# A change to a kernel

A Trainium2 kernel in Tile for eight cores. Each change is traced through the code before it is run; then its result is given, and at the end why.

## The inputs

From the reference program:

~~~python
D_MODEL = 1024
BATCH = 1
SEQ = 256
DEPTH = 2
GRID_W = 64
CTX_LEN = 256
RMS_EPS = 1e-6
ROPE_BASE = 10000.0
N_MOD = 6
RET_HEADS = 4
RET_DK = 64
RET_DV = 128
RET_CHUNK = 128
CONV_WIDTH = 512
MLA_HEADS = 8
MLA_Q_RANK = 384
MLA_KV_RANK = 256
MLA_NOPE = 64
MLA_ROPE = 32
MLA_V = 64
ATTN_BLOCK = 128
N_BRANCH = 3
N_EXPERTS = 16
N_GROUPS = 4
EXPERTS_PER_GROUP = N_EXPERTS // N_GROUPS
TOP_K = 2
D_EXPERT = 512
IN_SIZES = (RET_HEADS * RET_DK, RET_HEADS * RET_DK, RET_HEADS * RET_DV, RET_HEADS * RET_DV,
            CONV_WIDTH, CONV_WIDTH, CONV_WIDTH, MLA_Q_RANK, MLA_KV_RANK, MLA_ROPE, N_BRANCH * D_MODEL)
IN_COLS = sum(IN_SIZES)
kernel_name = "hybrid_retention_conv_mla_moe_dit"
~~~

The reference program's inputs, by name, type and shape, before any split over the cores:

~~~text
x: bfloat16 [1, 256, 1024]
c: bfloat16 [1, 1024]
ctx: bfloat16 [1, 256, 1024]
c_ctx: bfloat16 [1024]
w_ada: bfloat16 [2, 1024, 6144]
b_ada: bfloat16 [2, 6144]
norm1: bfloat16 [2, 1024]
norm2: bfloat16 [2, 1024]
w_in: bfloat16 [2, 1024, 6816]
ret_decay: bfloat16 [2, 2, 4]
ret_gn: bfloat16 [2, 512]
w_ret_o: bfloat16 [2, 512, 1024]
conv_w: bfloat16 [2, 512, 3]
w_conv_o: bfloat16 [2, 512, 1024]
mla_q_norm: bfloat16 [2, 384]
w_uq: bfloat16 [2, 384, 768]
mla_kv_norm: bfloat16 [2, 256]
w_ukv: bfloat16 [2, 256, 1024]
w_mla_o: bfloat16 [2, 512, 1024]
w_out: bfloat16 [2, 1024, 1024]
w_router: bfloat16 [1024, 16]
router_bias: bfloat16 [16]
w1: bfloat16 [2, 16, 1024, 512]
w3: bfloat16 [2, 16, 1024, 512]
w2: bfloat16 [2, 16, 512, 1024]
final_norm: bfloat16 [1024]
~~~

## The kernel

This version passes the check below. Parts that the changes do not touch are left out, as marked.

~~~python
import numpy as np
import concourse.bass as bass
from concourse import mybir
F32 = mybir.dt.float32
BF = mybir.dt.bfloat16
F16 = mybir.dt.float16
OP = mybir.AluOpType
AF = mybir.ActivationFunctionType
AX = mybir.AxisListType
EPS = 1e-6
SLOTS = (128, 96)
GROUPS = [list(range(8))]
ALL = ("core_a", "core_b", "hbm")
def dump(nc, name, ap):
    pass
def input_shard_spec():
    return {
        "w_ada": (None, None, ALL),
        "b_ada": (None, ALL),
        "w1": (None, ALL, None, None),
        "w3": (None, ALL, None, None),
        "w2": (None, ALL, None, None),
    }
def _rope_pair(ang):
    c = np.concatenate([np.cos(ang), np.cos(ang)], -1)
    s = np.concatenate([-np.sin(ang), np.sin(ang)], -1)
    return c, s
# ... lines 28 to 48 left out
def kernel(tc, ins, outs):
    nc = tc.nc
    V, S, G, T = nc.vector, nc.scalar, nc.gpsimd, nc.tensor
# ... lines 52 to 65 left out
    sl_np = np.concatenate([u_np, np.ones((128, 1, 128)), np.tile(tt_, (128, 1))[:, None], d_np], axis=1)
# ... lines 67 to 74 left out
    def after(inst, prev):
        tc.add_manual_dep(inst.ins, prev.ins.name, mybir.DependencyInfo(mybir.DependencyClass.Sync, mybir.DependencyReason.DATA),
                          reason="paced load")
    paced = []
    pace = [3]
    def load(out, in_, depth=None, gate=None):
        i = nc.sync.dma_start(out=out, in_=in_)
        depth = depth or pace[0]
        if len(paced) >= depth:
            after(i, paced[-depth])
        if gate is not None:
            after(i, gate)
        paced.append(i)
        return i
    def exchange(out, in_, **pat):
        with tc.collective(replica_groups=GROUPS, shared_outs=[out], sems=1) as cc:
            (recv,) = cc.sems
            inc = cc.remote_dma_broadcast_einops(out, in_, remote_sem=recv, **pat)
            cc.wait_inc(recv, inc, acquire=[out])
    def exchange_parts(parts, **pat):
        with tc.collective(replica_groups=GROUPS, shared_outs=[o for p in parts for o, _ in p], sems=len(parts)) as cc:
            incs = [sum(cc.remote_dma_broadcast_einops(o, i, remote_sem=sem, **pat) for o, i in p) for p, sem in zip(parts, cc.sems)]
            for p, sem, inc in zip(parts, cc.sems, incs):
                cc.wait_inc(sem, inc, acquire=[o for o, _ in p])
    from contextlib import ExitStack
    with ExitStack() as es:
        es.enter_context(tc.manual_schedule(engines={mybir.EngineType.SP}))
        cpool = es.enter_context(tc.sbuf_pool(name="const", bufs=1))
        wpool = es.enter_context(tc.sbuf_pool(name="wts", bufs=1))
        moep = es.enter_context(tc.sbuf_pool(name="moe", bufs=4))
        apool = es.enter_context(tc.sbuf_pool(name="act", bufs=1))
        tp = es.enter_context(tc.sbuf_pool(name="tmp", bufs=2))
        psb = es.enter_context(tc.psum_pool(name="psb", bufs=5))
        pst = es.enter_context(tc.psum_pool(name="pst", bufs=2))
        pss = es.enter_context(tc.psum_pool(name="pss", bufs=1))
        def big():
            return psb.tile([128, 512], F32, name="big")
        def trp():
            return pst.tile([128, 1024], BF, name="trp")
        def trh():
            return pst.tile([128, 1024], F16, name="trp")
        def small():
            return pss.tile([128, 512], F32, name="small")
        vrow = cpool.tile([28, 128], BF, name="vrow")
# ... lines 119 to 121 left out
        eye = cpool.tile([128, 128], F32, name="eye")
        nc.sync.dma_start(out=eye[:], in_=id_d[:, :])
        wada = [None, None]
        def load_ada(l, gate=None, free=False):
            wada[l] = wpool.tile([128, 8, 768], BF, name="wada", tag="wada")
            src = ins["w_ada"][l].rearrange("(k p) c -> p k c", p=128)
            for q in range(4):
                load(wada[l][:, 2 * q:2 * q + 2, :], src[:, 2 * q:2 * q + 2, :], gate=gate if q == 0 else None, depth=99 if free else 3)
        xt = apool.tile([128, 4, 1024], BF, name="xt", tag="bufA")
# ... lines 131 to 133 left out
        nrow = cpool.tile([56, 128], BF, name="nrow")
# ... lines 135 to 138 left out
        W = [dict(), dict()]
        def load_in(l, gate=None):
            w = W[l]
            wi = ins["w_in"][l].rearrange("(k p) c -> p k c", p=128)
            w["lat"] = wpool.tile([128, 8, 128], BF, name="wlat", tag="wlat")
            w["kv"] = wpool.tile([128, 8, 192], BF, name="wkv", tag="wkv")
            w["qg"] = wpool.tile([128, 8, 192], BF, name="wqg", tag="wqg")
            w["conv"] = wpool.tile([128, 8, 3, 128], BF, name="wconv", tag="wconv")
            load(w["lat"][:], wi[:, :, bass.ds(pid * 128 + 3072, 128)], gate=gate)
            load(w["kv"][:, :, 0:64], wi[:, :, bass.ds(hd_ * 64 + 256, 64)])
            load(w["kv"][:, :, 64:192], wi[:, :, bass.ds(hd_ * 128 + 512, 128)])
            load(w["qg"][:, :, 0:64], wi[:, :, bass.ds(hd_ * 64, 64)])
            load(w["qg"][:, :, 64:192], wi[:, :, bass.ds(hd_ * 128 + 1024, 128)])
        def load_conv(l, bs=(2, 1, 0), gate=None):
            w = W[l]
            wi = ins["w_in"][l].rearrange("(k p) c -> p k c", p=128)
            for b in bs:
                load(w["conv"][:, :, b, :], wi[:, :, bass.ds(hd_ * 128 + (1536 + 512 * b), 128)], gate=gate)
        def load_mid(l):
            w = W[l]
            w["uq"] = wpool.tile([128, 3, 192], BF, name="wuq", tag="wuq")
            w["ukv"] = wpool.tile([128, 2, 256], BF, name="wukv", tag="wukv")
            load(w["uq"][:], ins["w_uq"][l].rearrange("(k p) c -> p k c", p=128)[:, :, bass.ds(hd_ * 192, 192)])
            load(w["ukv"][:], ins["w_ukv"][l].rearrange("(k p) c -> p k c", p=128)[:, :, bass.ds(hd_ * 256, 256)])
            w["cw"] = wpool.tile([128, 3], BF, name="cw", tag="cw", bufs=2)
            w["gn"] = wpool.tile([128, 128], BF, name="gnr", tag="gnr")
            load(w["gn"][:], ins["ret_gn"][l][bass.ds(hd_ * 128, 128)].partition_broadcast(128))
            load(w["cw"][:], ins["conv_w"][l][bass.ds(hd_ * 128, 128), :])
        def load_gate(l, gate=None):
            w = W[l]
            wi = ins["w_in"][l].rearrange("(k p) c -> p k c", p=128)
            w["gate"] = wpool.tile([128, 8, 3, 128], BF, name="wgate", tag="wgate")
            for b in range(3):
                load(w["gate"][:, :, b, :], wi[:, :, bass.ds(pid * 128 + (3744 + 1024 * b), 128)], gate=gate if b == 0 else None)
        def load_bo(l, gate=None):
            w = W[l]
            w["bo"] = wpool.tile([128, 3, 4, 128], BF, name="wbo", tag="wbo")
            for b, nm in enumerate(("w_ret_o", "w_conv_o", "w_mla_o")):
                load(w["bo"][:, b], ins[nm][l].rearrange("(k p) c -> p k c", p=128)[:, :, bass.ds(pid * 128, 128)], gate=gate if b == 0 else None)
        def load_out(l, gate=None):
            W[l]["out"] = wpool.tile([128, 8, 1024], BF, name="wout", tag="wout")
            for q in range(8):
                load(W[l]["out"][:, q], ins["w_out"][l].rearrange("(k p) c -> p k c", p=128)[:, q], gate=gate if q == 0 else None)
        def load_moe(l, gate=None):
            W[l]["w1"], W[l]["w3"] = [], []
            for e in range(2):
                for nm in ("w1", "w3"):
                    t = moep.tile([128, 8, 512], BF, name="moew", tag="moew")
                    for q in range(4):
                        load(t[:, 2 * q:2 * q + 2], ins[nm][l, e].rearrange("(k p) c -> p k c", p=128)[:, 2 * q:2 * q + 2],
                             gate=gate if q == 0 else None)
                    W[l][nm].append(t)
        def load_w2(l, gate=None):
            t = wpool.tile([128, 2, 4, 1024], BF, name="w2", tag="wout")
            for e in range(2):
                for q in range(4):
                    load(t[:, e, q], ins["w2"][l, e].rearrange("(k p) c -> p k c", p=128)[:, q], gate=gate if e + q == 0 else None)
            W[l]["w2"] = t
        rd = cpool.tile([128, 2, 2], BF, name="rd")
        nc.scalar.dma_start(out=rd[:], in_=ins["ret_decay"][:, :, bass.ds(hd_, 1)].rearrange("l d o -> l (d o)").partition_broadcast(128))
        tdt = cpool.tile([128, 4, 2, 128], F16, name="tdt")
        load(tdt[:], dt_d[bass.ds(half, 1)].rearrange("o p a t c -> (o p) a t c"))
        late = {}
        def load_rest(gate):
            load_in(0, gate=gate)
            tst = cpool.tile([128, 256], F32, name="tst")
            load(tst[:], st_d[:, :])
            thf = cpool.tile([128, 512], F32, name="thf")
            load(thf[:], hf_d[bass.ds(half, 1)].rearrange("o p c -> (o p) c"))
            load_mid(0)
            load_conv(0, bs=(2, 1))
            late.update(tst=tst, thf=thf)
        def load_rest2(gate):
# ... lines 212 to 214 left out
            wr = cpool.tile([128, 8, 16], BF, name="wr")
            load(wr[:], ins["w_router"].rearrange("(k p) e -> p k e", p=128))
            rb = cpool.tile([128, 16], BF, name="rb")
            load(rb[:], ins["router_bias"][:].partition_broadcast(128))
            xo = apool.tile([64, 1024], BF, name="xo", tag="f2b")
            load(xo[0:32, :], ins["x"][0][bass.ds(pid * 32, 32), :])
            load(xo[32:64, :], ins["ctx"][0][bass.ds(pid * 32, 32), :])
            tsl = cpool.tile([128, 6, 128], F16, name="tsl")
            load(tsl[:], sl_d[:, :, :])
            tsel = cpool.tile([16, 6, 128], F32, name="tsel")
            load(tsel[:], se_d[:, :, :])
            return wr, rb, xo, tsl, tsel
        idb = cpool.tile([128, 128], BF, name="idb")
        V.tensor_copy(idb[:], eye[:])
        idh = cpool.tile([128, 128], F16, name="idh")
        V.tensor_copy(idh[:], eye[:])
        onesb = cpool.tile([128, 128], F16, name="onesb")
        V.memset(onesb[:], 1.0)
        zero = cpool.tile([128, 128], F16, name="zero")
        V.memset(zero[:], 0.0)
        mhalf = cpool.tile([128, 1], F32, name="mhalf")
# ... lines 236 to 238 left out
        for l in range(2):
            rgs.append(cpool.tile([128, 8], F32, name=f"rgs{l}"))
            rt8.append(cpool.tile([128, 8], F32, name=f"rt8_{l}"))
            V.memset(rgs[l][:], -1e30)
            V.memset(rt8[l][:], -2e30)
        def rsqrt_of(out, in_, scale, eps, affine=True):
            p, n = out.shape[0], out.shape[1]
            if affine:
                xx = tp.tile([128, 64], F32, name="rsq_x", tag="rsq_x")[:p, :n]
                V.tensor_scalar(xx, in_, scale, eps, OP.mult, OP.add)
            else:
                xx = in_
            return G.tensor_tensor(out, xx, mhalf[:p, 0:1].to_broadcast([p, n]), OP.pow)
        def warm(n, prev, lhs=None, rhs=None):
            t = big()
            for i in range(n):
                mm = T.matmul(t[:], lhsT=idh[:] if lhs is None else lhs, rhs=tsl[:, 0:4].rearrange("p a b -> p (a b)") if rhs is None else rhs,
                              start=True, stop=True)
                if i == 0 and prev is not None:
                    after(mm, prev)
        mods = [None, None]
        DER = [dict(), dict()]
        def ada(l):
# ... lines 262 to 267 left out
            mm = cpool.tile([128, 6, 2], F32, name=f"modmine{l}")
# ... lines 269 to 271 left out
            mods[l] = cpool.tile([128, 8, 12], F32, name=f"mods{l}")
            return mm_op, lambda: exchange(mods[l][:], mm[:].rearrange("p j s -> p (j s)"), repeat="R p f -> S p R f")
        def derive(l, gate=None):
            mv = mods[l][:].rearrange("p r (j s) -> p (r j) s", s=2)
            d = DER[l]
            for nm, idx, nrm in (("s1", 1, 0), ("s4", 4, 16)):
                d[nm] = cpool.tile([128, 8, 2], F32, name=f"{nm}_{l}")
                i = V.scalar_tensor_tensor(d[nm][:], mv[:, 8 * idx:8 * idx + 8, :], 1.0,
                                       nT[:, nrm + 8 * l:nrm + 8 * l + 8].unsqueeze(2).to_broadcast([128, 8, 2]),
                                       OP.add, OP.mult)
                if gate is not None:
                    after(i, gate)
            d["m2"] = cpool.tile([128, 8, 2], F32, name=f"m2_{l}")
            i = V.tensor_scalar(d["m2"][:], mv[:, 16:24, :], 0.5, None, OP.mult)
            if gate is not None:
                after(i, gate)
            d["b0"], d["b3"], d["m5"] = mv[:, 0:8, :], mv[:, 24:32, :], mv[:, 40:48, :]
        rb5 = cpool.tile([128, 16], F32, name="rb5")
        def router_weights(l, gate=None):
            d = DER[l]
            NS = 2 - l
            d["wr"] = cpool.tile([128, 8, 2, 16], F32, name="wr2", tag="wr2")
# ... lines 294 to 296 left out
            wrf = cpool.tile([128, 8, 16], F32, name="wrf", tag="wrf")
# ... lines 298 to 305 left out
            KK = (4, 2)[l]
            bt = small()
            T.matmul(bt[0:16, 0:128], lhsT=d["b3"].rearrange("p k s -> p (k s)"), rhs=eye[:], start=True, stop=True)
            b3t = tp.tile([16, 128], F32, name="b3t", tag="b3t", bufs=1)
            S.activation(b3t[:], bt[0:16, 0:128], AF.Copy)
            d["cb"] = cpool.tile([64, 16], F32, name="cb", tag="cb")
            V.tensor_copy(d["cb"][0:32 * NS], cp[0:32 * NS, 0:16])
            return b3t
        def shift_rows(l, b3t):
            d = DER[l]
            KK = (4, 2)[l]
            bp = big()
            for kk in range(KK):
                T.matmul(bp[:, 128 * kk:128 * kk + 128], lhsT=tsel[:, 4 * l + kk, :], rhs=b3t[:], start=True, stop=True)
            d["b3row"] = cpool.tile([128, 512], F16, name="b3row", tag="b3row")
            S.activation(d["b3row"][:, 0:128 * KK], bp[:, 0:128 * KK], AF.Copy)
        hT = apool.tile([128, 8, 2, 258], F16, name="hT", tag="hT")
        G.memset(hT[:, :, :, 0:1], 0.0)
        G.memset(hT[:, :, :, 257:258], 0.0)
        junk4 = apool.tile([128, 4, 1024], BF, name="junk4", tag="bufB")
        xss = cpool.tile([128, 4], F32, name="xss")
        xrs = cpool.tile([128, 4], F32, name="xrs")
# ... lines 328 to 335 left out
        vT = cpool.tile([128, 28], F32, name="vT")
        V.tensor_copy(vT[:], vps[:, 0:28])
        nT = cpool.tile([128, 50], F32, name="nT")
        sct = cpool.tile([128, 16], F32, name="sct")
        S.activation(sct[:], vT[:, 0:16], AF.Tanh, scale=0.5)
        V.scalar_tensor_tensor(sct[:], sct[:], 1.0, vT[:, 0:16], OP.add, OP.mult)
        scb = cpool.tile([128, 2, 2, 8], F16, name="scb")
# ... lines 343 to 347 left out
        ps = big()
        for t in range(4):
            T.matmul(ps[:, 128 * t:128 * t + 128], lhsT=xrs[:, t:t + 1].to_broadcast([128, 128]), rhs=eye[:], start=True, stop=True)
        rrow = apool.tile([128, 512], F32, name="rrow", tag="f2a")
        S.activation(rrow[:], ps[:], AF.Copy)
        xs0 = wpool.tile([128, 8, 512], F32, name="xs0", tag="wout")
# ... lines 354 to 366 left out
        nab = cpool.tile([128, 4], F32, name="nab")
        rdf = cpool.tile([128, 4], F32, name="rdf")
        lg = cpool.tile([128, 4], F32, name="lg")
# ... lines 370 to 376 left out
        def decay_mask(l, gate):
            dm = cpool.tile([128, 4, 128], F16, name=f"dm{l}")
            e1 = tp.tile([128, 2, 128], F32, name="dm_b", tag="cu", bufs=1)
            e2 = tp.tile([128, 2, 128], F32, name="dm_c", tag="cy", bufs=1)
# ... lines 381 to 384 left out
            a1 = tp.tile([128, 2, 128], F32, name="dm_a", tag="pxs", bufs=1)
# ... lines 386 to 392 left out
        LO_POOL = (0, 1, 2, 4)
        hlo = apool.tile([128, 8, 2, 258], F16, name="hlo", tag="xhT")
# ... lines 395 to 409 left out
        lsc = cpool.tile([128, 2, 8], F32, name="lsc")
        lsel = cpool.tile([128, 2, 1], F32, name="lsel")
# ... lines 412 to 415 left out
        def rope(out1, src, c_t, s_t, sel, shape):
            t1 = tp.tile([128, 128], F32, name="rope_t", tag="rope_t")
            t2 = tp.tile([128, 128], F32, name="rope_u", tag="rope_u")
# ... lines 419 to 428 left out
        def sel16(v, i):
            return v.rearrange("p g (a two e) -> p g a two e", two=2, e=8)[:, :, :, i, :]
        def sel64(v, i):
            return v[:, :, 32 * i:32 * i + 32]
        for l in range(2):
            w = W[l]
            d = DER[l]
            NS = 2 if l == 0 else 1
            SL = SLOTS[l]
            TQ = NS * 128
            TT = NS * 256
            TW = NS * 32
            HP = l == 0
            hs = [hT, hlo] if HP else [hT]
            NT = len(hs)
            PE_ORDER = tc.manual_schedule(engines={mybir.EngineType.PE})
            PE_ORDER.__enter__()
            hos = [apool.tile([128, 8, 2, 130], F16, name="hown", tag=("hown", "bufB")[u]) for u in range(NT)]
            def own_half(u, kk, eng):
                eng.tensor_copy(hos[u][:, kk].rearrange("p k s t -> p (k s) t"),
                                hs[u][:, kk].rearrange("p k s t -> p (k s) t")[:, :, bass.ds(half * 128, 130)])
# ... lines 450 to 463 left out
            latm = apool.tile([128, 2, 512], F16, name="latm", tag="latm")
            VA_ORDER = tc.manual_schedule(engines={mybir.EngineType.DVE, mybir.EngineType.Activation})
            VA_ORDER.__enter__()
            lsq = tp.tile([128, 512], F16, name="lsq", tag="pe")
# ... lines 468 to 475 left out
            lss = tp.tile([128, 4], F32, name="lss", tag="lss")
# ... lines 477 to 480 left out
            lats = [apool.tile([128, 8, 2, 256], F16, name="lat", tag="bufA")]
            if HP:
# ... lines 483 to 485 left out
                lats.append(wpool.tile([128, 8, 2, 256], F16, name="latlo", tag="wada"))
# ... lines 487 to 495 left out
            lsa = tp.tile([128, 8, 4], F32, name="lsa", tag="lsa")
            kvm = apool.tile([128, 2, 192], F16, name="kvm", tag="kvm")
            kvs = apool.tile([128, 2, 2, 192], F16, name="kvs", tag="kvs")
            kva = wpool.tile([128, 8, 2, 192], F16, name="kva", tag="wout")
            pairs_v = pskv[:, 0:384].rearrange("p (s c) -> p s c", s=2)
            with tc.collective(replica_groups=GROUPS, shared_outs=[lsa[:], kva[:]] + [t[:] for t in lats], sems=3) as cc:
# ... lines 502 to 509 left out
                POOL_ORDER = tc.manual_schedule(engines={mybir.EngineType.Pool})
# ... lines 511 to 514 left out
                mrs = tp.tile([128, 6], F32, name="mrs", tag="mrs")
                mrt = tp.tile([128, 6], F32, name="mrt", tag="mrt")
# ... lines 517 to 522 left out
                cwf = cpool.tile([128, 3], F32, name="cwf", tag="cwf")
                after(G.tensor_copy(cwf[:], w["cw"][:]), lss_op)
                w["cwf"] = cwf
                rq = apool.tile([128, NS, 64], F16, name="rq", tag="rq")
                psq = big()
                def qg_part(s):
                    for k in range(8):
                        for q in range(NT):
                            T.matmul(psq[:, 192 * s:192 * s + 192], lhsT=hos[q][:, k, s, 1:129], rhs=w["qg"][:, k, :],
                                     start=(k == 0 and q == 0), stop=(k == 7 and q == NT - 1))
                sg = apool.tile([128, NS, 128], F32, name="sg", tag="sg")
                def qg_heads():
                    v = psq[:, 0:192 * NS].rearrange("p (t c) -> p t c", t=NS)
                    rope([rq[:, 0:1, :]], v[:, 0:1, 0:64], thf[:, 256:320].unsqueeze(1), thf[:, 320:384].unsqueeze(1), sel64, (1, 64))
                    if NS == 2:
                        V.tensor_copy(rq[:, 1, :], v[:, 1, 0:64])
                def sg_heads():
                    v = psq[:, 0:192 * NS].rearrange("p (t c) -> p t c", t=NS)
                    S.activation(sg[:], v[:, :, 64:192], AF.Tanh, scale=0.5)
                    V.scalar_tensor_tensor(sg[:], sg[:], 1.0, v[:, :, 64:192], OP.add, OP.mult)
                nt = 4 + NS
                kq = apool.tile([64, 6, 128], F16, name="kq", tag="kq")
                def kq_turn():
                    tps = trh()
                    for t in range(4):
                        T.transpose(tps[0:64, 128 * t:128 * t + 128], kvs[:, t % 2, t // 2, 0:64], idh[:])
                    for s in range(NS):
                        T.transpose(tps[0:64, 512 + 128 * s:640 + 128 * s], rq[:, s, :], idh[:])
                    if NS == 2:
                        S.activation(kq[:, 0:nt, :].rearrange("p t c -> p (t c)"), tps[0:64, 0:128 * nt], AF.Copy)
                    else:
                        V.tensor_copy(kq[:, 0:nt, :].rearrange("p t c -> p (t c)"), tps[0:64, 0:128 * nt])
# ... lines 555 to 558 left out
                zrc = apool.tile([128, 2, TQ], F16, name="zrc", tag="zrc")
                cps = {}
                def conv_proj(b):
                    ps = big()
                    for k in range(8):
                        for q in range(NT):
                            T.matmul(ps[:, 0:NS * 130], lhsT=w["conv"][:, k, b, :], rhs=hos[q][:, k, 0:NS, :].rearrange("p s t -> p (s t)"),
                                     start=(k == 0 and q == 0), stop=(k == 7 and q == NT - 1))
                    cps[b] = ps[:, 0:NS * 130].rearrange("p (s t) -> p s t", s=NS)
                gt = apool.tile([128, 3, TT], F16, name="gt", tag="gt")
                gps = {}
                def gate_proj(b, k0=0, k1=8):
                    if k0 == 0:
                        gps[b] = big()
                    for k in range(k0, k1):
                        T.matmul(gps[b][:, 0:TT], lhsT=w["gate"][:, k, b, :], rhs=hT[:, k, 0:NS, 1:257], start=(k == 0), stop=(k == 7))
                    if k1 == 8:
                        S.activation(gt[:, b, :], gps[b][:, 0:TT], AF.Tanh, scale=0.5)
                cu = tp.tile([128, NS, 130], F32, name="cu", tag="cu", bufs=1)
                def conv_u():
                    V.tensor_tensor(cu[:], cps[1], pxs[:], OP.mult)
                def conv_z():
                    cy = tp.tile([128, NS, 128], F32, name="cy", tag="cy", bufs=1)
                    V.tensor_scalar(cy[:], cu[:, :, 0:128], w["cwf"][:, 0:1], None, OP.mult)
                    V.scalar_tensor_tensor(cy[:], cu[:, :, 1:129], w["cwf"][:, 1:2], cy[:], OP.mult, OP.add)
                    V.scalar_tensor_tensor(cy[:], cu[:, :, 2:130], w["cwf"][:, 2:3], cy[:], OP.mult, OP.add)
                    V.tensor_tensor(zrc[:, 1, :].rearrange("p (s t) -> p s t", s=NS), cy[:], cps[0][:, :, 1:129], OP.mult)
                conv_proj(2)
                pxs = tp.tile([128, NS, 130], F32, name="pxs", tag="pxs", bufs=1)
# ... lines 588 to 594 left out
            for u in range(NT):
                qo = apool.tile([128, 3, NS, 128], F16, name="qo", tag=f"qo{u}")
# ... lines 597 to 599 left out
            if l == 0:
                pace[0] = 99
                wr, rb, xo, tsl, tsel = load_rest2(lsa_in)
            load_out(l, gate=lsa_in)
            pace[0] = 3
            G.tensor_copy(kvs[:].rearrange("p h s c -> p h (s c)"), kva[:, bass.ds(hd_ * 2, 2)].rearrange("p h s c -> p h (s c)"))
            G.tensor_tensor(sg[:], sg[:], w["gn"][:].unsqueeze(1).to_broadcast([128, NS, 128]), OP.mult)
            kv2 = [apool.tile([128, 4, 2, 3, 64], F16, name="kv2", tag=f"kv2_{u}") for u in range(NT)]
# ... lines 608 to 626 left out
            qv = ps[:, 0:192 * NS].rearrange("p (g c) -> p g c", c=96)
            sps = small()
            for t in range(4):
                for u in range(NT):
                    T.matmul(sps[:, 32 * t:32 + 32 * t], lhsT=lats[u][0:32, 5, t // 2, 128 * (t % 2):128 * (t % 2) + 128],
                             rhs=idh[0:32, 0:32], start=(u == 0), stop=(u == NT - 1))
            if l == 0:
                load_ada(1)
            load_moe(l)
# ... lines 636 to 642 left out
            def q_heads(u):
                qT = apool.tile([96, 2 * NS, 128], F16, name="qT", tag=f"qT{u}")
                tps = trh()
                for g in range(2 * NS):
                    T.transpose(tps[0:96, 128 * g:128 * g + 128], qm2[u][:, g, :], idh[:])
                V.tensor_copy(qT[:].rearrange("p g c -> p (g c)"), tps[0:96, 0:256 * NS])
                qTs.append(qT)
            q32 = tp.tile([128, 2 * NS, 96], F32, name="q32", tag="q32", bufs=1)
            qm2 = [apool.tile([128, 2 * NS, 96], F16, name="qm", tag=f"qm{u}") for u in range(NT)]
            def kv_evac(u):
                ps = kvp[u]
                for t in range(2):
                    pv = ps[:, 256 * t:256 * t + 256].rearrange("p (h b c) -> p h b c", h=2, b=2)
                    tt = 2 * u + t
                    S.activation(kv2[0][:, tt, :, 0::2, :], pv, AF.Copy, scale=mrs[:, tt:tt + 1])
                    if HP:
                        for bb in range(2):
                            V.scalar_tensor_tensor(kv2[1][:, tt, :, 2 * bb, :], pv[:, :, bb, :], mrs[:, tt:tt + 1],
                                                   kv2[0][:, tt, :, 2 * bb, :], OP.mult, OP.subtract)
            kv_evac(0)
            if HP:
                for s in range(NS):
                    S.activation(q32[:, 2 * s:2 * s + 2, :], qv[:, 2 * s:2 * s + 2, :], AF.Copy, scale=mrs[:, 4 + s:5 + s])
                rope([q32[:, :, 64:96]], q32[:, :, 64:96], *qr_t, sel16, (2 * NS, 32))
                S.activation(qm2[0][:], q32[:], AF.Copy)
                G.tensor_tensor(qm2[1][:], q32[:], qm2[0][:], OP.subtract)
                r32 = tp.tile([128, 4, 32], F32, name="r32", tag="r32")
# ... lines 670 to 685 left out
            am = apool.tile([128, 6, 128], F16, name="am", tag="am")
            def ret_scores():
                ps = big()
                for t in range(4):
                    T.matmul(ps[:, 128 * t:128 * t + 128], lhsT=kq[:, t, :], rhs=kq[:, 4, :], start=True, stop=True)
                V.tensor_tensor(am[:, 0:4, :].rearrange("p t c -> p (t c)"), ps[:],
                                dmask[l][:].rearrange("p t c -> p (t c)"), OP.mult)
                if NS == 2:
                    ps = big()
                    for t in range(2):
                        T.matmul(ps[:, 128 * t:128 * t + 128], lhsT=kq[:, 2 + t, :], rhs=kq[:, 5, :], start=True, stop=True)
                    V.tensor_tensor(am[:, 4:6, :].rearrange("p t c -> p (t c)"), ps[:, 0:256],
                                    dmask[l][:, 0:2, :].rearrange("p t c -> p (t c)"), OP.mult)
            def k_heads(u):
                kT = apool.tile([96, 2, 512], F16, name="kT", tag=("b2a", "kT1")[u])
                tps = trh()
                for h in range(2):
                    for t in range(4):
                        T.transpose(tps[0:96, 512 * h + 128 * t:512 * h + 128 * t + 128],
                                    kv2[u][:, t, h].rearrange("p a c -> p (a c)")[:, 0:96], idh[:])
                    if h == 0:
                        V.tensor_copy(kT[:, 0, :], tps[0:96, 0:512])
                    else:
                        S.activation(kT[:, 1, :], tps[0:96, 512:1024], AF.Copy)
                kTs.append(kT)
# ... lines 711 to 722 left out
            zt = apool.tile([128, NS, 128], F16, name="zt", tag="zt")
            def ret_out():
# ... lines 725 to 730 left out
                yss = tp.tile([128, 2], F32, name="yss", tag="yss")
                yrs = tp.tile([128, 2], F32, name="yrs", tag="yrs")
                for s in range(NS):
                    junk = tp.tile([128, 128], BF, name="yjunk", tag="yjunk")
# ... lines 735 to 741 left out
            PQ = [(0, 0), (0, 1), (1, 0)] if HP else [(0, 0)]
            zm = apool.tile([128, TQ], F16, name="zm", tag="zm")
            ops = small()
            om = tp.tile([128, NS, 128], F16, name="om", tag="om")
# ... lines 746 to 748 left out
            def scores(i):
# ... lines 750 to 755 left out
                mx = tp.tile([128, 4], F32, name="mx", tag="mx", bufs=4)
                V.tensor_reduce(mx[:, 1:2], ps[:, 0:nk], AX.X, OP.max, negate=True)
                pe = tp.tile([128, 512], F16, name="pe", tag="pe")
# ... lines 759 to 761 left out
            def weigh(i):
                s, h = pairs[i]
                mx, pe, nk, k0 = soft[i]
                tps = trh()
                for t in range(nk // 128):
                    T.transpose(tps[:, 128 * t:128 * t + 128], pe[:, 128 * t:128 * t + 128], idh[:])
                pT = tp.tile([128, 512], F16, name="pT", tag="pT")
                V.tensor_copy(pT[:, 0:nk], tps[:, 0:nk])
                soft[i] = (mx, pT, nk, k0)
            def values(i):
                s, h = pairs[i]
                mx, pT, nk, k0 = soft[i]
                oc = 128 * s + 64 * h
                for t in range(nk // 128):
                    for u in range(NT):
                        T.matmul(ops[:, oc:oc + 64], lhsT=pT[:, 128 * t:128 * t + 128], rhs=kv2[u][:, k0 // 128 + t, h, 2, :],
                                 start=(t == 0 and u == 0), stop=(t == nk // 128 - 1 and u == NT - 1))
                om_ops.append(V.tensor_scalar(om[:, s, 64 * h:64 * h + 64], ops[:, oc:oc + 64], mx[:, 3:4], None, OP.mult))
            def om_turn():
                tps = trh()
                for s in range(NS):
                    T.transpose(tps[:, 128 * s:128 * s + 128], om[:, s, :], idh[:])
                return V.tensor_copy(zm[:], tps[:, 0:TQ])
# ... lines 785 to 807 left out
            zrca = apool.tile([128, 8, 2, TQ], F16, name="zrca", tag="bufB")
            zma = apool.tile([128, 8, TQ], F16, name="zma", tag="bufA")
            ZX = tc.collective(replica_groups=GROUPS, shared_outs=[zrca[:], zma[:]], sems=2)
# ... lines 811 to 834 left out
            if l == 0:
                x_own = apool.tile([128, 8, 64], F32, name="x_own", tag="x_own", bufs=2)
# ... lines 837 to 843 left out
            def branch(b):
                ps = big()
                for h in range(4):
                    src = zrca[:, 2 * h:2 * h + 2, b, :] if b < 2 else zma[:, 2 * h:2 * h + 2, :]
                    mm = T.matmul(ps[:, 0:TT], lhsT=w["bo"][:, b, h, :],
                             rhs=src.rearrange("p f (s t) -> p s f t", s=NS) if NS == 2 else src,
                             start=(h == 0), stop=(h == 3))
                last_mm[0] = mm
                return ps
            macc = apool.tile([128, TT], F32, name="macc", tag="f2a")
            m1 = apool.tile([128, TT], F32, name="m1", tag="f2b")
            mb = apool.tile([128, TT], F16, name="mb", tag="mb")
# ... lines 856 to 869 left out
            mo = apool.tile([128, 8, TW], F16, name="mo", tag="mo")
# ... lines 871 to 880 left out
            def per_tok(v):
                if NS == 2:
                    return v.rearrange("p k s -> p (k s)").unsqueeze(2).to_broadcast([128, 2 * v.shape[1], 32])
                return v[:, :, 0:1].to_broadcast([128, v.shape[1], 32])
            def ks(v):
                return v.rearrange("p k (s a) -> p (k s) a", s=NS) if NS == 2 else v
            xm = apool.tile([128, 8, TW], F32, name="xm", tag="xm")
            HALVES = (slice(0, 4), slice(4, 8))
# ... lines 889 to 891 left out
            NQ = 128 // TW
            KK = 8 // NQ
            dump(nc, f"xm{l}", xm[:])
            def row_rstd(xin, groups=1, bcast=False):
                sq = tp.tile([128, 8, 64], F16, name="sq", tag="sq", bufs=1)
# ... lines 897 to 899 left out
                P = TW * groups
# ... lines 901 to 903 left out
                rs = tp.tile([128, 1], F32, name="rs", tag="rs")
# ... lines 905 to 911 left out
            PE_ORDER = tc.manual_schedule(engines={mybir.EngineType.PE})
            PE_ORDER.__enter__()
            def clear(t):
                return T.matmul(t[:, 0:4 * SL], lhsT=zero[:], rhs=tsl[:, 0:4].rearrange("p a b -> p (a b)")[:, 0:4 * SL], start=True, stop=False)
# ... lines 916 to 920 left out
            h2 = apool.tile([128, KK, NQ, TW], F16, name="h2", tag="h2")
# ... lines 922 to 931 left out
            h2k = apool.tile([128, KK, 128], F16, name="h2k", tag="qT0")
            V.scalar_tensor_tensor(h2k[:].rearrange("p k f -> p (k f)"), tps[:, 0:128 * KK], rs[:, 0:1], d["b3row"][:, 0:128 * KK], OP.mult, OP.add)
            h2a = apool.tile([128, 8, KK, 128], F16, name="h2a", tag="xhT")
            N = TW
            lg2 = tp.tile([128, 16], F32, name="lg2", tag="lg2")
            V.scalar_tensor_tensor(lg2[:N], lgt[0:N, 0:16], rs[0:N, 0:1], d["cb"][0:N], OP.mult, OP.add)
            sco = tp.tile([128, 16], F32, name="sco", tag="sco")
            bia = tp.tile([128, 16], F32, name="bia", tag="bia")
# ... lines 940 to 942 left out
            prs = tp.tile([128, 4, 6], F32, name="prs", tag="prs")
# ... lines 944 to 950 left out
            gr2 = tp.tile([128, 8], F32, name="gr2", tag="gr2")
            V.match_replace(gr2[:N], t8[:N], gs[:N], 1e30)
            pen = tp.tile([128, 4], F32, name="pen", tag="pen")
            V.tensor_scalar(pen[:N], gr2[:N, 0:4], 1e29, 10.0, OP.subtract, OP.mult)
            msk = tp.tile([128, 16], F32, name="msk", tag="msk")
            V.tensor_tensor(msk[:N].rearrange("p (g e) -> p g e", g=4), b4, pen[:N].unsqueeze(2).to_broadcast([N, 4, 4]), OP.min)
            t8b = tp.tile([128, 8], F32, name="t8b", tag="t8b")
            V.max(t8b[:N], msk[:N])
            V.memset(t8b[:N, 2:8], -2e30)
            mr = tp.tile([128, 16], F32, name="mr", tag="mr")
            V.match_replace(mr[:N], t8b[:N], msk[:N], 1e30)
            den = tp.tile([128, 2], F32, name="den", tag="den")
            V.scalar_tensor_tensor(mr[:N], mr[:N], 1e29, sco[:N], OP.is_ge, OP.mult, accum_out=den[:N, 0:1])
            V.reciprocal(den[:N, 1:2], den[:N, 0:1])
            gw = tp.tile([128, 16], F16, name="gw", tag="gw")
            gw_op = V.tensor_scalar(gw[:N], mr[:N], den[:N, 1:2], None, OP.mult)
            dump(nc, f"gw{l}", gw[:N])
            gall = tp.tile([128, 8, 16], F16, name="gall", tag="gall")
            ga = tp.tile([128, 8, 2], F16, name="ga", tag="ga")
# ... lines 970 to 980 left out
            mk = tp.tile([128, 8, 2], F16, name="mk", tag="mk")
# ... lines 982 to 988 left out
            pos = tp.tile([128, 8, 2], F32, name="pos", tag="pos")
            warm(2, V.tensor_scalar(pos[:], mk[:], -4096.0, 4096.0, OP.mult, OP.add))
            V.tensor_tensor(pos[:], pos[:], pp[:, 0:16].rearrange("p (r e) -> p r e", e=2), OP.add)
            mall = tp.tile([128, 8, 16], F16, name="mall", tag="mall")
            V.tensor_scalar(mall[0:TW], gall[0:TW], 0.0, None, OP.is_gt)
            V.tensor_copy(ga[0:TW], gall[0:TW, :, bass.ds(pid * 2, 2)])
            cnt = tp.tile([1, 1], I32, name="cnt", tag="cnt")
            def count_slots():
                for r in range(8):
                    T.matmul(pp[0:32, 64:80], lhsT=tsl[0:TW, 2, 0:32], rhs=mall[0:TW, r, :], start=(r == 0), stop=(r == 7))
                V.tensor_reduce(cnt[:], pp[0:1, 64:80], AX.X, OP.max)
            fs = apool.tile([128, 8, TT], F16, name="fs", tag="bufB")
            ENG = [mybir.EngineType.PE, mybir.EngineType.Activation, mybir.EngineType.DVE, mybir.EngineType.Pool, mybir.EngineType.SP]
            def expert_pass(base):
                if base:
                    pb_ = tp.tile([128, 8, 2], F32, name="pos_b", tag="pos_b")
                    V.tensor_scalar(pb_[:], pos[:], -float(base), None, OP.add)
                else:
                    pb_ = pos
                pg = apool.tile([128, 2, 2048], F16, name="pg", tag="bufA")
                P = pg[:, 0, :].rearrange("p (r e c) -> p r e c", r=8, e=2)
                hg = pg[:, 1, :].rearrange("p (k e c) -> p k e c", k=8, e=2)
                pk = [big() for _ in range(4)] if base else pk0
                def place(k):
                    return pk[k // 2][:, 2 * SL * (k % 2):2 * SL * (k % 2) + 2 * SL]
                if base:
                    for t in pk:
                        clear(t)
                for r in range(8):
                    for e in range(2):
                        (G if r in (2, 4, 6) and e and not base else V).tensor_scalar(P[:, r, e, 0:SL], tsl[:, 3, 0:SL], pb_[:, r, e:e + 1], None, OP.is_equal)
                    for kk in range(KK):
                        for q in range(NQ):
                            rows = slice(TW * q, TW * q + TW)
                            T.matmul(place(q * KK + kk), lhsT=h2a[rows, r, kk, :], rhs=P[rows, r, :, 0:SL], start=False,
                                     stop=(r == 7 and (q * KK + kk) % 2 == 1))
                for k in range(4):
                    src = pk[k][:, 0:4 * SL].rearrange("p (k e c) -> p k e c", e=2, k=2)
                    if k % 2 == 0:
                        S.activation(hg[:, 2 * k:2 * k + 2, :, 0:SL], src, AF.Copy)
                    else:
                        V.tensor_copy(hg[:, 2 * k:2 * k + 2, :, 0:SL], src)
                if not base:
                    count_slots()
                gp = small()
                for e2 in range(2):
                    for r in range(8):
                        T.matmul(gp[0:SL, e2:e2 + 1], lhsT=P[0:TW, r, e2, 0:SL], rhs=ga[0:TW, r, e2:e2 + 1], start=(r == 0), stop=(r == 7))
                gsl = tp.tile([128, 2], F32, name="gsl", tag="gsl")
                V.tensor_scalar(gsl[0:SL], gp[0:SL, 0:2], 0.5, None, OP.mult)
                PT = apool.tile([128, 2, TT], F16, name="PT", tag="b2b")
                tps = trh()
                for e2 in range(2):
                    for r in range(8):
                        T.transpose(tps[0:SL, TT * e2 + TW * r:TT * e2 + TW * r + TW], P[0:TW, r, e2, 0:SL], idh[0:TW, 0:TW])
                S.activation(PT[0:SL].rearrange("p e t -> p (e t)"), tps[0:SL, 0:2 * TT], AF.Copy)
                hid = apool.tile([128, 2, 4, 128], F16, name="hid", tag="b2a")
                fsl = apool.tile([128, 2, 1024], F16, name="fsl", tag="hown")
                for e in range(2):
                    pa, pb = big(), big()
                    if e == 0:
                        for t in (pa, pb):
                            clear(t)
                        for k in range(8):
                            for m in range(4):
                                for t, nm in ((pa, "w1"), (pb, "w3")):
                                    T.matmul(t[:, SL * m:SL * m + SL], lhsT=w[nm][e][:, k, 128 * m:128 * m + 128],
                                             rhs=hg[:, k, e, 0:SL], start=False, stop=(k == 7 and m == 3))
                    else:
                        for t, nm in ((pa, "w1"), (pb, "w3")):
                            for m in range(4):
                                for k in range(8):
                                    T.matmul(t[:, SL * m:SL * m + SL], lhsT=w[nm][e][:, k, 128 * m:128 * m + 128],
                                             rhs=hg[:, k, e, 0:SL], start=(k == 0), stop=(k == 7))
                    sa = tp.tile([128, 512], F16, name="sa", tag="pe")
                    S.activation(sa[:, 0:4 * SL], pa[:, 0:4 * SL], AF.Tanh, scale=0.5)
                    V.scalar_tensor_tensor(sa[:, 0:4 * SL], sa[:, 0:4 * SL], 1.0, pa[:, 0:4 * SL], OP.add, OP.mult)
                    first[0] = V.tensor_tensor(hid[:, e, :, 0:SL], sa[:, 0:4 * SL].rearrange("p (m c) -> p m c", m=4),
                                    pb[:, 0:4 * SL].rearrange("p (m c) -> p m c", m=4), OP.mult)
                for e in range(2):
                    for hh in range(2):
                        ps = big()
                        for m in range(4):
                            T.matmul(ps[0:SL, :], lhsT=hid[:, e, m, 0:SL], rhs=w["w2"][:, e, m, 512 * hh:512 * hh + 512],
                                     start=(m == 0), stop=(m == 3))
                        if hh == 0:
                            S.activation(fsl[0:SL, e, 0:512], ps[0:SL, :], AF.Copy, scale=gsl[0:SL, e:e + 1])
                        else:
                            V.tensor_scalar(fsl[0:SL, e, 512:1024], ps[0:SL, :], gsl[0:SL, e:e + 1], None, OP.mult)
                for c in range(8):
                    ps = big()
                    for e in range(2):
                        pass_mm[0] = T.matmul(ps[:, 0:TT], lhsT=fsl[0:SL, e, 128 * c:128 * c + 128], rhs=PT[0:SL, e, :], start=(e == 0), stop=(e == 1))
                    if base > SL:
                        V.tensor_tensor(fs[:, c, :], ps[:, 0:TT], fs[:, c, :], OP.add)
                    elif c % 2 == 0:
                        S.activation(fs[:, c, :], ps[:, 0:TT], AF.Copy)
                    else:
                        V.tensor_copy(fs[:, c, :], ps[:, 0:TT])
            first, pass_mm = [None], [None]
            expert_pass(0)
            PE_ORDER.__exit__(None, None, None)
            over = nc.values_load(cnt[0:1, 0:1], engines=ENG, min_val=0, max_val=512)
            pass_done, pass_end = first[0], pass_mm[0]
            if l == 0:
# ... lines 1094 to 1097 left out
                derive(1, gate=pass_done)
            def send(fr):
                exchange_parts([[(fr[:, pc], fs[:, 2 * pc:2 * pc + 2, :]) for pc in range(2 * hf, 2 * hf + 2)] for hf in range(2)],
                               rearrange="R p c (S t) -> S p R c t")
            def sum_up(fr):
                sums = [big(), big()]
                for hf in range(2):
                    for r in range(8):
                        T.matmul(sums[hf][:, 0:4 * TW].rearrange("p (a c t) -> p a c t", a=2, c=2), lhsT=idh[:], rhs=fr[:, 2 * hf:2 * hf + 2, r],
                                 start=(r == 0), stop=(r == 7))
                return sums
            def add_f(out, fr):
                sums = sum_up(fr)
                if out is not xm and l == 0:
                    warm(3, None)
                for hf in range(2):
                    kk = slice(4 * hf, 4 * hf + 4)
                    t = out[:, kk, :] if out is not xm else tp.tile([128, 4, TW], F32, name="fadd", tag="pxs", bufs=1)[:]
                    i = V.tensor_tensor(ks(t), ks(sums[hf][:, 0:4 * TW].rearrange("p (k c) -> p k c", k=4)), per_tok(d["m5"][:, kk]), OP.mult)
                    V.tensor_tensor(out[:, kk, :], t, xm[:, kk, :], OP.add)
                return i
            xnew = apool.tile([128, 8, TW], F32, name="xnew", tag="x_own", bufs=2)
            fr = apool.tile([128, 4, 8, 2, TW], F16, name="fr", tag="hT")
            send(fr)
            def more_passes(base):
                if base < TT:
                    with tc.If(over > base):
                        expert_pass(base)
                        more_passes(base + SL)
            def overflow():
                expert_pass(SL)
                more_passes(2 * SL)
                fr2 = apool.tile([128, 4, 8, 2, TW], F16, name="fr2", tag="bufA")
                send(fr2)
                add_f(xm, fr2)
            if l == 0:
                with tc.If(over > SL):
                    overflow()
                PE_ORDER = tc.manual_schedule(engines={mybir.EngineType.PE})
# ... lines 1137 to 1140 left out
                PE_END = PE_ORDER
# ... lines 1142 to 1144 left out
                xs = apool.tile([128, 8, TW], F32, name="xs", tag="f2a")
                V.tensor_tensor(ks(xs[:]), ks(xnew[:]), per_tok(d1["s1"][:]), OP.mult)
                h1 = apool.tile([128, 8, TW], F16, name="h1", tag="h2")
# ... lines 1148 to 1152 left out
                hT = apool.tile([128, 8, 2, 258], F16, name="hT", tag="hT")
# ... lines 1154 to 1159 left out
            else:
                def final(xnew):
                    PE_ORDER = tc.manual_schedule(engines={mybir.EngineType.PE})
                    PE_ORDER.__enter__()
                    warm(6, pass_mm[0])
                    add_f(xnew, fr)
                    xs = apool.tile([128, 8, TW], F16, name="xs", tag="f2a")
                    V.tensor_tensor(xs[:], xnew[:], nT[:, 32:40].unsqueeze(2).to_broadcast([128, 8, TW]), OP.mult)
                    rs = row_rstd(xnew[:])
                    tps = trh()
                    for k in range(8):
                        T.transpose(tps[0:32, 128 * k:128 * k + 128], xs[:, k, :], idh[:])
                    oo = apool.tile([32, 2, 512], BF, name="oo", tag="f2b")
                    S.activation(oo[:, 0], tps[0:32, 0:512], AF.Copy, scale=rs[0:32])
                    V.tensor_scalar(oo[:, 1], tps[0:32, 512:1024], rs[0:32], None, OP.mult)
                    oall = [apool.tile([32, 8, 512], BF, name="oall", tag="bufA"), wpool.tile([32, 8, 512], BF, name="oall", tag="wada")]
# ... lines 1176 to 1180 left out
                with tc.If(over > SL):
                    overflow()
                    final(apool.tile([128, 8, TW], F32, name="xnew", tag="x_own", bufs=2))
~~~

## The check

Each version is built for the chip and then run in the instruction-level simulator with its race detector on. The run must end, and the outputs must be finite and agree with the reference within bounds. A version can fail by a data race, a semaphore race, a deadlock, NaN or inf, wrong values, a read of memory that it has not written, or a refusal by the build. The simulator fills memory that was never written with NaN and refuses most reads of bytes that still belong to an earlier tile. Tile gives a tile its slot at its first write; tiles of one tag take their slots in the order in which the code first writes them, while other ready work may be reordered; a deadlock over slots is found when the kernel is built. The race detector takes semaphore waits and drains, with what follows from them, as order. Queue order serves between TensorE's matmuls and transposes, except in the row-tile case below; on another engine it does not order a compute instruction's write after an earlier compute instruction's read, whatever the distance. It also counts as data races, when nothing orders them, two engines on one PSUM bank and 32-partition quadrant, reads included; two matmuls from different row tiles of one tiling mode into one bank and quadrant; and two Pool instructions in which different Q7 cores both read or both write the same 16 partitions, the cores being counted from each operand's start partition. A wait on an engine's compute instruction covers its earlier compute instructions. Most reads of SBUF or PSUM bytes last written under another tensor's name are refused, padding included.

## Change 1, to the kernel above

~~~diff
--- before.py
+++ after.py
@@ -136,7 +136,7 @@
             src_ = ins[nm_] if nm_ != "final_norm" else ins[nm_][:].unsqueeze(0)
             n_ = src_.shape[0] * src_.shape[1] // 128
             load(nrow[r0_:r0_ + n_, :], src_.rearrange("l (k p) -> (l k) p", p=128))
-        W = [dict(), dict()]
+        W = [dict(w1=[], w3=[]), dict(w1=[], w3=[])]
         def load_in(l, gate=None):
             w = W[l]
             wi = ins["w_in"][l].rearrange("(k p) c -> p k c", p=128)
@@ -179,14 +179,13 @@
             W[l]["out"] = wpool.tile([128, 8, 1024], BF, name="wout", tag="wout")
             for q in range(8):
                 load(W[l]["out"][:, q], ins["w_out"][l].rearrange("(k p) c -> p k c", p=128)[:, q], gate=gate if q == 0 else None)
-        def load_moe(l, gate=None):
-            W[l]["w1"], W[l]["w3"] = [], []
-            for e in range(2):
+        def load_moe(l, es=(0, 1), gate=None):
+            for e in es:
                 for nm in ("w1", "w3"):
                     t = moep.tile([128, 8, 512], BF, name="moew", tag="moew")
                     for q in range(4):
                         load(t[:, 2 * q:2 * q + 2], ins[nm][l, e].rearrange("(k p) c -> p k c", p=128)[:, 2 * q:2 * q + 2],
-                             gate=gate if q == 0 else None)
+                             gate=gate if e + q == 0 and nm == "w1" else None)
                     W[l][nm].append(t)
         def load_w2(l, gate=None):
             t = wpool.tile([128, 2, 4, 1024], BF, name="w2", tag="wout")
@@ -632,7 +631,7 @@
                              rhs=idh[0:32, 0:32], start=(u == 0), stop=(u == NT - 1))
             if l == 0:
                 load_ada(1)
-            load_moe(l)
+            load_moe(l, (0, 1) if l == 0 else (1,))
             kr_t = tst[:, 0:128].rearrange("p (t c) -> p t c", t=4), tst[:, 128:256].rearrange("p (t c) -> p t c", t=4)
             qr_t = thf[:, 0:64 * NS].rearrange("p (g c) -> p g c", c=32), thf[:, 128:128 + 64 * NS].rearrange("p (g c) -> p g c", c=32)
             if NS == 2:
@@ -1028,20 +1027,21 @@
                         S.activation(hg[:, 2 * k:2 * k + 2, :, 0:SL], src, AF.Copy)
                     else:
                         V.tensor_copy(hg[:, 2 * k:2 * k + 2, :, 0:SL], src)
-                if not base:
-                    count_slots()
-                gp = small()
-                for e2 in range(2):
-                    for r in range(8):
-                        T.matmul(gp[0:SL, e2:e2 + 1], lhsT=P[0:TW, r, e2, 0:SL], rhs=ga[0:TW, r, e2:e2 + 1], start=(r == 0), stop=(r == 7))
+                PT = apool.tile([128, 2, TT], F16, name="PT", tag="b2b")
                 gsl = tp.tile([128, 2], F32, name="gsl", tag="gsl")
-                V.tensor_scalar(gsl[0:SL], gp[0:SL, 0:2], 0.5, None, OP.mult)
-                PT = apool.tile([128, 2, TT], F16, name="PT", tag="b2b")
-                tps = trh()
-                for e2 in range(2):
-                    for r in range(8):
-                        T.transpose(tps[0:SL, TT * e2 + TW * r:TT * e2 + TW * r + TW], P[0:TW, r, e2, 0:SL], idh[0:TW, 0:TW])
-                S.activation(PT[0:SL].rearrange("p e t -> p (e t)"), tps[0:SL, 0:2 * TT], AF.Copy)
+                def slot_views():
+                    if not base:
+                        count_slots()
+                    gp = small()
+                    for e2 in range(2):
+                        for r in range(8):
+                            T.matmul(gp[0:SL, e2:e2 + 1], lhsT=P[0:TW, r, e2, 0:SL], rhs=ga[0:TW, r, e2:e2 + 1], start=(r == 0), stop=(r == 7))
+                    V.tensor_scalar(gsl[0:SL], gp[0:SL, 0:2], 0.5, None, OP.mult)
+                    tps = trh()
+                    for e2 in range(2):
+                        for r in range(8):
+                            T.transpose(tps[0:SL, TT * e2 + TW * r:TT * e2 + TW * r + TW], P[0:TW, r, e2, 0:SL], idh[0:TW, 0:TW])
+                    S.activation(PT[0:SL].rearrange("p e t -> p (e t)"), tps[0:SL, 0:2 * TT], AF.Copy)
                 hid = apool.tile([128, 2, 4, 128], F16, name="hid", tag="b2a")
                 fsl = apool.tile([128, 2, 1024], F16, name="fsl", tag="hown")
                 for e in range(2):
@@ -1065,6 +1065,8 @@
                     V.scalar_tensor_tensor(sa[:, 0:4 * SL], sa[:, 0:4 * SL], 1.0, pa[:, 0:4 * SL], OP.add, OP.mult)
                     first[0] = V.tensor_tensor(hid[:, e, :, 0:SL], sa[:, 0:4 * SL].rearrange("p (m c) -> p m c", m=4),
                                     pb[:, 0:4 * SL].rearrange("p (m c) -> p m c", m=4), OP.mult)
+                    if e == 0:
+                        slot_views()
                 for e in range(2):
                     for hh in range(2):
                         ps = big()
@@ -1084,8 +1086,8 @@
                     elif c % 2 == 0:
                         S.activation(fs[:, c, :], ps[:, 0:TT], AF.Copy)
                     else:
-                        V.tensor_copy(fs[:, c, :], ps[:, 0:TT])
-            first, pass_mm = [None], [None]
+                        fs_op[0] = V.tensor_copy(fs[:, c, :], ps[:, 0:TT])
+            first, pass_mm, fs_op = [None], [None], [None]
             expert_pass(0)
             PE_ORDER.__exit__(None, None, None)
             over = nc.values_load(cnt[0:1, 0:1], engines=ENG, min_val=0, max_val=512)
@@ -1095,6 +1097,9 @@
                 load_conv(1)
                 load_mid(1)
                 load_gate(1)
+                pace[0] = 99
+                load_moe(1, (0,), gate=fs_op[0])
+                pace[0] = 3
                 derive(1, gate=pass_done)
             def send(fr):
                 exchange_parts([[(fr[:, pc], fs[:, 2 * pc:2 * pc + 2, :]) for pc in range(2 * hf, 2 * hf + 2)] for hf in range(2)],
~~~

### Trace

1. Hunks in order.
 - `W = [dict(w1=[], w3=[]), ...]`: the weight lists now exist from the start.
 - `load_moe(l, es=(0, 1), gate=None)`: loads a chosen set of experts; tag `moew` in pool `moe`, `bufs=4`; the gate goes only to the first piece of e=0, w1.
 - Call site in the layer loop: layer 0 loads both experts, layer 1 only expert 1.
 - `expert_pass`: `count_slots`, the `gp` matmuls, `gsl`, the transposes and `PT` move into `slot_views()`; PSUM pools `pss` and `pst`, tags `b2b`, `gsl`.
 - The e loop calls `slot_views()` after expert 0's `hid` write.
 - `fs_op[0]` records the odd-c `V.tensor_copy` into `fs`.
 - After layer 0's `expert_pass(0)`: `pace[0] = 99`, `load_moe(1, (0,), gate=fs_op[0])`, `pace[0] = 3`.

2. List contents. Layer 0's call appends e=0 then e=1 to `W[0]["w1"]` and `W[0]["w3"]`. For layer 1 the early call appends e=0, and the later `(1,)` call appends e=1. So `w[nm][e]` indexes the right expert in both layers. The shapes `[128, 8, 512]` and the four pieces `2 * q:2 * q + 2` are unchanged. Closed by the order of the two appends.

3. Gate condition. For layer 0 `gate` is None, so nothing is gated. In the early call, e=0, q=0, nm="w1" gives the single gated DMA. The call with `(1,)` passes no gate. `fs_op` holds the copy for c=7 after `expert_pass(0)`, since `base > SL` is false at base 0 and c=1, 3, 5, 7 take the else branch. It is not None at the call. Later assignments during traced overflow passes do not change the already added edge.

4. Does moving `slot_views` break its readers? `gsl` is read in the second e loop (`scale=gsl[0:SL, e:e + 1]`), after the call at e=0. `PT` is read in the c loop, later still. `P` lives in `pg`, which nothing else in the pass overwrites. `cnt` is read by `values_load` after the pass, and at base 0 `count_slots()` runs inside the call. Each byte is written before its read.

5. PSUM slots under the move. `psb` has five buffers. With base 0, `pk0` holds four until the `hg` evacuations, then `pa, pb` follow as before. `slot_views` takes no `big()`. It takes one `small()` from a pool of one, and `pp`'s last uses, in `count_slots`, are still ahead of `gp`. The last reader of `pp` is the `cnt` reduce on VectorE, which waits for nothing issued later on PE. `trh()` has two slots and is evacuated by the ScalarE copy into `PT`. `PT` (tag `b2b`) and `hid` (tag `b2a`) have different tags, so writing `hid` first creates no inversion. PE order is e=0 matmuls, slot views, e=1 matmuls; the last wait only for `hg`, weights and two free `big` slots. No cycle here.

6. Group flags in the moved block: `gp` uses start at r=0 for each e2 in its own column, closed by stop at r=7 before the next begins. It is a complete group sequence, with no other group open in its bank. The e=0 groups in `pa, pb` are in other tiles and end at k=7, m=3 before `slot_views` is called. That closes the accumulation question.

7. Slots of `moew`, by hand. Layer 0's first writes: slot order w1/e0, w3/e0, w1/e1, w3/e1, four of four. The early call for layer 1 writes tile five (w1/e0) and tile six (w3/e0). These need the slots of layer 0's `W[0]["w1"][0]` and `W[0]["w3"][0]` released, since no fifth buffer exists. Per slot one tile is 8·512·2 = 8192 bytes per partition, and the pool stays at four.

8. Who still reads layer 0's expert 0 tiles after the early call? After it the code traces `send(fr)` and, for l=0, `with tc.If(over > SL): overflow()`. `overflow` calls `expert_pass(SL)`, that is base 128, and `more_passes(2 * SL)`. With TT = 512 the nested passes are at 256 and 384. Each runs `T.matmul(t[:, SL * m:SL * m + SL], lhsT=w[nm][e][:, k, ...]`, with `w = W[0]`; e=0 reads exactly the two old tiles. So the last accessors of the old tiles stand inside the If, after the new tiles' first writes in the code.

9. Does the gate on `fs_op[0]` help? It orders the load after the base-0 pass only; the overflow passes are not covered. The slot release depends on all accessors, including those in the If, so tile five's DMA must come after the If block.

10. Can the load be moved behind the If? It is issued by `nc.sync.dma_start`, and `tc.manual_schedule(engines={mybir.EngineType.SP})` was entered for the whole kernel, so SP's instructions keep the written order. `over` is loaded into registers on `ENG`, which contains SP, so the If's branch also stands on SP, behind the loads. An If is scheduled as one unit. The load therefore waits for a release that depends on reads inside the If, while the If waits for its place behind the load on SP. The cycle does not depend on the run-time value of `over`: slot allocation happens while building.

11. Was this present earlier? Previously layer 1's `load_moe` was called in the layer loop of l=1, after layer 0's If. The printed `load_conv(1)`, `load_mid(1)` and `load_gate(1)` standing at the same spot use tags `wconv`, `wuq`, `wukv`, `cw`, `gnr` and `wgate`, which printed `expert_pass` never reads. `w2`, which the pass does read, is not reloaded there in the printed lines. Only `moew` gains the inversion.

12. Weighing. The list split, gating and moved slot views close. The slot inversion on `moew` is met while building, on every schedule: a new tile's first write stands on SP before the If whose passes last read the old tile. Some lines of `expert_pass`'s surroundings are left out, but the deciding reads are printed. The forecast is a deadlock over slots; what remains uncertain is only how the builder places the If relative to SP's fixed order.

Verdict before the run: it deadlocks (chance of passing: 5 in 100).

### Result

The version deadlocked.

~~~text
concourse.bass_interp.DeadlockException: Deadlock detected!
Tile hT_2862 (needed by I-2863, InstMemset from kernel.py::1159) is waiting for a slot of tag 'hT' (without tag= or offset=, a tile's tag is its name) of pool 'act' (bufs=1); all of that tag's slots are held by fr_1749.
Tile moew_1732 (needed by I-1733, InstDMACopy from kernel.py::81) is waiting for a slot of tag 'moew' (without tag= or offset=, a tile's tag is its name) of pool 'moe' (bufs=4); all of that tag's slots are held by moew_696, moew_701, moew_706, moew_711.
If the tiles on a line above must be live at the same time, raise bufs= for their tag or give some of them another tag.
Core 0, ins I-1734, InstDMACopy from kernel.py::81 deadlocked waiting for instruction I-1733, InstDMACopy from kernel.py::81 to start in instruction I-1734
Core 0, ins I-1735, InstDMACopy from kernel.py::81 deadlocked waiting for instruction I-1734, InstDMACopy from kernel.py::81 to start in instruction I-1735
Core 0, ins I-1741, InstDMACopy from kernel.py::81 deadlocked waiting for instruction I-1740, InstDMACopy from concourse/kernels/
~~~

## Trying a fix

Step 10, with step 8: `moew_1732`, first written by I-1733, needs a slot held by `moew_696`, `moew_701`, `moew_706` or `moew_711`. The `hT_2862`/`fr_1749` line likely follows from the blocked If. The early load belongs behind that If, its gate captured before `overflow()`.

~~~diff
--- before.py
+++ after.py
@@ -1092,5 +1092,5 @@
             PE_ORDER.__exit__(None, None, None)
             over = nc.values_load(cnt[0:1, 0:1], engines=ENG, min_val=0, max_val=512)
-            pass_done, pass_end = first[0], pass_mm[0]
+            pass_done, pass_end, pass_fs = first[0], pass_mm[0], fs_op[0]
             if l == 0:
                 load_in(1)
@@ -1098,7 +1098,4 @@
                 load_mid(1)
                 load_gate(1)
-                pace[0] = 99
-                load_moe(1, (0,), gate=fs_op[0])
-                pace[0] = 3
                 derive(1, gate=pass_done)
             def send(fr):
@@ -1139,4 +1136,7 @@
                 with tc.If(over > SL):
                     overflow()
+                pace[0] = 99
+                load_moe(1, (0,), gate=pass_fs)
+                pace[0] = 3
                 PE_ORDER = tc.manual_schedule(engines={mybir.EngineType.PE})
                 PE_ORDER.__enter__()
~~~

Every reader of layer 0's expert weights now stands before the two new tiles, so their slots can be released ahead of the loads on SP. The pool stays at four and no space is added. `pass_fs` names the base-0 copy, outside the If. The list order stays expert 0, then expert 1. What remains is a fault in the moved slot views or in left-out lines that the deadlock hid; that weighs little. Chance of passing: 87 in 100.

The patched version passed the check.

The run confirms that the two early tiles were the fault: with their loads behind the If the build ends and the outputs agree, in the simulator and not on a chip. It cures the fault and keeps the list split and the moved slot views. It gives up issuing the expert 0 loads before the If. No run tested the captured gate `pass_fs` alone, and no other printed place needs mending. The remark on `hT_2862` was a guess at left-out lines.

## Why change 1 failed

Rule, from the code and the build's report: a tile's slot is free only after all its accessors, those inside a later If included, and a manually ordered queue cannot pass a first write that waits. Before the change these lines were protected because `load_moe(l)` for layer 1 ran only in the next trip of the layer loop, after layer 0's If.

On a chip. The build stops while the instructions are being ordered, so no program exists and nothing reaches a chip.

The trace in hindsight. The forecast before the first run was right, by the real cause. Steps 8 and 10 decided it, with the count of four used slots in step 7. Recounted, the passes at 128, 256 and 384, the 8192 bytes per partition for a tile and the odd c for `fs_op` hold. Step 7 is false in "These need the slots of layer 0's `W[0]["w1"][0]` and `W[0]["w3"][0]` released": the message lists all four tiles as holders, and any one freed would serve the waiting tile. Step 10's If branch on SP was inferred from `ENG`; the message shows only the SP chain, and the patched run, in which these loads stand behind the If, agrees with it. Step 5 spoke of `pp`, whose allocation is in left-out lines. The patched version keeps the list split and the moved slot views and passes the check, which settles those doubts for the check.

To carry over. When a prefetch into a fully used tag is moved earlier on a manually ordered queue, list every remaining reader of the old tiles, conditional blocks later in the code included, and check that for each new tile at least one old tile has no reader that must wait behind the new tile's first write, as a conditional block does whose branch stands on that queue.
